# A change to a kernel

A Trainium2 kernel in raw Bass. Each change is traced through the code before it is run; then its result is given, and at the end why.

## The inputs

From the reference program:

~~~python
D_MODEL = 1024
BATCH = 1
SEQ = 1024
DEPTH = 1
HEAD_DIM = 64
DIL_GROUPS = ((128, 1), (512, 4), (2048, 16))
N_DIL_GROUPS = 3
A_HEADS_PER_GROUP = 4
A_HEADS = N_DIL_GROUPS * A_HEADS_PER_GROUP
A_WIDTH = A_HEADS * HEAD_DIM
A_OUT = A_HEADS_PER_GROUP * HEAD_DIM
SB_HEADS = 8
SB_WIDTH = SB_HEADS * HEAD_DIM
BLOCK = 128
ROPE_THETA = 10000.0
MEM_LEN = 256
X_HEADS = 4
X_HEAD_DIM = 128
X_WIDTH = X_HEADS * X_HEAD_DIM
D_FF = ((8 * D_MODEL // 3 + 127) // 128) * 128
CONV_WIDTH = 3
EPS = 1e-6
IN_COLS = 3 * A_WIDTH + 3 * SB_WIDTH + 2 * D_MODEL
CHUNK = 64
N_META = 16
Q_BLOCK = 128
NEG_INF = -1e30
ROPE_BASE = 10000.0
FOX_HEADS = 8
FOX_HEAD_DIM = D_MODEL // (2 * FOX_HEADS)
FOX_WIDTH = FOX_HEADS * FOX_HEAD_DIM
MLA_HEADS = 8
MLA_NOPE_DIM = 64
MLA_ROPE_DIM = 32
MLA_V_DIM = D_MODEL // (2 * MLA_HEADS)
MLA_Q_RANK = D_MODEL // 4
MLA_KV_RANK = D_MODEL // 8
MLA_QK_DIM = MLA_NOPE_DIM + MLA_ROPE_DIM
MLA_WIDTH = MLA_HEADS * MLA_V_DIM
D_IN = sum(IN_SPLITS)
def setup_inputs(seed=0):
    out = dict(first_inputs(seed))
    for name, value in second_inputs(seed + 1).items():
        if name != "x":
            out[name + "_2"] = value
    return out
def setup_inputs(seed=0):
    import zlib
    import numpy as np
    out = dict(_drawn_inputs(seed))
    spreads = {}
    factors = {'ln_mix_g': 3.94,
     'b_gate': 8.0,
     'ln_x_g': 8.0,
     'ln_mem_g': 8.0,
     'q_norm_2': 6.078,
     'kv_norm_2': 3.896,
     'ln_ffn_g': 5.76,
     'conv_b': 6.079}
    for name, (base, spread) in spreads.items():
        noise = np.random.default_rng([zlib.crc32(name.encode()), seed]).standard_normal(out[name].shape)
        drawn = base * np.exp(spread * noise) if base else spread * noise
        out[name] = __import__('jax').numpy.asarray(drawn.astype(out[name].dtype))
    for name, factor in factors.items():
        out[name] = (out[name] * factor).astype(out[name].dtype)
    return out
~~~

## The kernel

This version passes the check below. Parts that the changes do not touch are left out, as marked.

~~~python
from contextlib import ExitStack
import concourse.bass as bass
from concourse import mybir
F32 = mybir.dt.float32
F32R = mybir.dt.float32r
BF16 = mybir.dt.bfloat16
ACT = mybir.ActivationFunctionType
ALU = mybir.AluOpType
AX_X = mybir.AxisListType.X
P = 128
D = 1024
C = D // P
T = 1024
NT = T // P
HALF = 512
MEM = 256
META = 16
HD = 64
# ... lines 19 to 34 left out
CQ, CKV, KR, MGATE = 2056, 2312, 2440, 2472
class Stage:
    def __init__(self, prev, iters, jobs, units, tiles):
        self.iters, self.jobs, self.units, self.tiles = iters, jobs, units, tiles
# ... lines 39 to 52 left out
    def done(self, i, k):
        kind = self.jobs[k]
        if kind == "w":
            return True, self.w0 + i * self.tiles + self.jobs[:k + 1].count("w")
# ... lines 57 to 63 left out
    def tile(self, i, w):
        return self.w0 + i * self.tiles + w
# ... lines 66 to 74 left out
NUP = 2 * D_FF // P
V_BGATE = 7 * C
V_CONVW = V_BGATE + 2 * C
# ... lines 78 to 83 left out
    out, unit = [], 0
# ... lines 85 to 112 left out
def pair_order():
    out, unit = [("kvm", 0), ("vtm", 1)], 2
# ... lines 115 to 122 left out
    def second(h, x, riders):
        nonlocal n
        half, j = blocks[x]
        emit("p2", h, half, j, n)
# ... lines 127 to 131 left out
        if n >= LAG + 1:
            out.append(("pv",) + (lambda m: (m // 14,) + blocks[m % 14] + (m,))(n - LAG - 1))
# ... lines 134 to 149 left out
    for m in range(28 - LAG, 28):
        out.append(("pv", 1) + blocks[m % 14] + (m,))
    assert unit == 58
    return out
LAG = 3
ROWS = 126
def x_order():
    out, unit = [], 0
# ... lines 158 to 162 left out
    assert unit == X_UNITS
    return out
X_UNITS = 16
def program(nc, a, out):
# ... lines 167 to 199 left out
    NTILES = last.w0 + last.iters * last.tiles
# ... lines 201 to 203 left out
    with ExitStack() as ctx:
        def sem(name):
            return ctx.enter_context(nc.semaphore(name))
        def sb(name, shape, dt=F32, where=ctx):
            return where.enter_context(nc.sbuf_tensor(name, shape, dt))
# ... lines 209 to 301 left out
        with ExitStack() as s:
# ... lines 303 to 315 left out
            mtL = [sb(f"maxT_low{h}", [NT, P], F32R, s) for h in range(2)]
            vtm = sb("vtm", [P, META], F32, s)
            uF = vtF = sb("uF", [P, T], F32, s)
            dF = sb("dF", [P, T], F32, s)
            with ExitStack() as s2:
                p32 = sb("probs", [P, 2, HALF], F32, s2)
                VH = sb("v_high", [P, NT + 1, MW], F32R, s2)
                VL = sb("v_low", [P, NT + 1, MW], F32R, s2)
# ... lines 324 to 329 stand in the diff
                    rope_m = sb("rope_m", [P, T + META], F32, s3)
        pX = [nc.alloc_sbuf_tensor_at(f"pX{n}", [P, 4, MEM], F32, offset=shift_at + n * T * 4) for n in range(2)]
        sQL = [nc.alloc_sbuf_tensor_at(f"sb_query_low{h}", [P, T], F32R, offset=h_at + (6 + h) * T * 4) for h in range(2)]
        over = [h_at]
        def over_h(name, shape):
            t_ = nc.alloc_sbuf_tensor_at(name, shape, F32R, offset=over[0])
            over[0] += shape[1] * 4
            assert over[0] <= h_at + C * T * 4
            return t_
        PH = [over_h(f"probs_high{n}", [P, HALF]) for n in range(4)]
        PL = [over_h(f"probs_low{n}", [P, HALF]) for n in range(4)]
# ... lines 341 to 351 left out
        c_landed = sem("c_landed")
        c_ready = sem("c_ready")
        x_landed = [sem(f"x_landed{n}") for n in range(4)]
        w_landed = [sem(f"w_landed{n}") for n in range(2)]
        w_high = sem("w_high_ready")
        w_ready = sem("w_ready")
        tile_done = sem("tile_done")
        job_done = sem("job_done")
        job_free = [sem(f"job_free{n}") for n in range(2)]
        unit_done = sem("unit_done")
        unit_free = [sem(f"unit_free{n}") for n in range(4)]
        n_row, n_var, n_fin, n_keep = (
            sem(x) for x in ("n_rstd_row_ready", "n_second_variance", "n_fin_step", "n_kept"))
        n_sq, sq_used, n_std, n_rs, n_tmp, n_hi, n_lo = (
            sem(x) for x in ("n_square", "n_square_used", "n_std", "n_rstd", "n_scaled", "n_high", "n_low"))
        spilled = sem("residual_spilled")
        a_q, a_row, a_pv, a_dve, a_y = (
            sem(x) for x in ("a_qk_ready", "a_shift_ready", "a_prob_used", "a_dve_step", "a_y_ready"))
        y_high, y_low, reloaded, g_t, g_h, g_m = (
            sem(x) for x in ("y_high_ready", "y_low_ready", "residual_reloaded", "mix_ready", "mix_high_ready",
                             "mix_low_ready"))
        w_part = sem("w_part_landed")
        x_neg, x_exp, x_rs, x_scl, x_pv, x_oh, x_ol = (
            sem(x) for x in ("x_minus_max_ready", "x_exp_done", "x_sums_inverted", "x_probs_scaled", "x_prob_used",
                             "x_out_high_ready", "x_out_low_ready"))
        f_tap = sem("conv_taps_done")
        f_c, f_c1, f_act, f_prod, f_hi, f_lo = (
            sem(x) for x in ("conv_started", "conv_tap1", "silu_done", "act_ready", "act_high_ready",
                             "act_low_ready"))
        l_dve, l_act, l_cs, l_hl, l_spill = (
            sem(x) for x in ("decay_dve_step", "decay_act_step", "decay_scanned", "decay_split", "decay_spilled"))
        k_set, kx_in = sem("second_block_set"), [sem(f"key_rows_landed{h}") for h in range(2)]
# ... lines 384 to 389 stand in the diff
            sem(x) for x in ("f_q_high_ready", "f_k_high_ready", "f_k_low_ready", "f_qk_parts_ready"))
        p_rows = [sem(f"p_rows_landed{h}") for h in range(2)]
        rope2_in, q_nope, k_nope, r_dve, q_rot, q_rh, m_qk = (
            sem(x) for x in ("rope2_landed", "q_nope_ready", "k_nope_ready", "rope_dve_step", "q_rope_ready",
                             "q_rope_high_ready", "m_qk_parts_ready"))
        o_high, o_low, g_rows = sem("o_high_ready"), sem("o_low_ready"), sem("gain_rows_landed")
        k_out = [sem(f"kept_out{n}") for n in range(4)]
        y_done, y_sq, y_std, y_rs, y_scaled = (
            sem(x) for x in ("y_block_done", "y_squared", "y_std", "y_rstd", "y_scaled"))
        y_taken = [sem(f"y_taken{n}") for n in range(2)]
        y_lan = sem("residual_by_token_landed")
        out_ready, out_stored = sem("out_ready"), [sem(f"out_stored{n}") for n in range(2)]
        a_swap, a_turn, a_vfree = (sem(x) for x in ("a_swapped_ready", "a_values_turned", "a_values_taken"))
        a_rows = [sem(f"a_row_landed{n}") for n in range(2)]
        rope_in = sem("rope_tables_landed")
        s_abs, s_e, s_l, s_sp, s_tri, s_acc, s_pv, s_zero = (
            sem(x) for x in ("sb_minus_abs", "sb_exp", "sb_log", "sb_softplus_ready", "sb_sums_done",
                             "sb_carry_ready", "sb_weights_used", "sb_carry_zeroed"))
        s_hi, s_lo, s_qh, s_kh, s_set = (
            sem(x) for x in ("sb_soft_high_ready", "sb_soft_low_ready", "sb_query_high_ready", "sb_key_high_ready",
                             "sb_constants_set"))
        masks_cast = sem("masks_cast")
        def wait_done(eng, st, i, k):
            w, v = st.done(i, k)
            eng.wait_ge(tile_done if w else job_done, v)
# ... lines 415 to 418 left out
        def wait_unit_freed(eng, st, i, u):
            eng.wait_ge(unit_free[st.bank(u)], st.units_before(i, u) + 1)
        def wait_bank(eng, st, i, u):
            eng.wait_ge(unit_free[st.bank(u)], st.units_before(i, u))
# ... lines 423 to 445 left out
        NORM = {}
# ... lines 447 to 455 left out
        def norm_act(act, name):
            st, src, width, _, d, dst, sq_, nrm_ = NORMS[name]
            call, base, split = NORM[name]
            cs, nt, rows = src.shape[1], max(width // P, 1), min(width, P)
            if base:
                act.wait_ge(sq_used, base)
            if sq_ is nrm_:
                act.wait_ge(n_lo, split)
# ... lines 464 to 473 left out
            nc.scalar.activation(std[0:rows, 0:nt], norm_sum[0:rows, 0:2 * nt:2], ACT.Sqrt,
                                 scale=1.0 / d, bias=eps[0:rows, :]).then_inc(n_std, 1)
            if name == "fin":
                act.wait_ge(n_var, 1)
                nc.scalar.activation(fin_t[:, 3, :], fin_t[:, 2, :], ACT.Sqrt, scale=1.0 / d, bias=eps[:, :])\
# ... lines 479 to 482 left out
        def norm_sums(pe, name, c):
            st, src, width, _, d, dst, sq_, nrm_ = NORMS[name]
            call, base, split = NORM[name]
            cs, nt, rows = src.shape[1], max(width // P, 1), min(width, P)
            pe.wait_ge(n_sq, base + c + 1)
            for t in range(nt):
                mm = nc.tensor.matmul(norm_sum[0:rows, 2 * t:2 * t + 2], sq_[c % 2][:, t * rows:(t + 1) * rows],
# ... lines 490 to 492 left out
        def norm_pe(pe, name, first=0):
            st, src, width, _, d, dst, sq_, nrm_ = NORMS[name]
            call, base, split = NORM[name]
            cs, nt, rows = src.shape[1], max(width // P, 1), min(width, P)
# ... lines 497 to 501 left out
            for t in range(nt):
                mm = nc.tensor.matmul(norm_row[:, t * rows:(t + 1) * rows],
                                      rstd[0:rows, t:t + 1].broadcast_to([rows, P]), ident[0:rows, 0:rows],
                                      start=True, stop=True)
            mm.then_inc(n_row, 1)
        def norm_dve(dve, name):
            st, src, width, g_, d, dst, sq_, nrm_ = NORMS[name]
            call, base, split = NORM[name]
            cs, nt, rows = src.shape[1], max(width // P, 1), min(width, P)
# ... lines 511 to 522 left out
            else:
                nc.vector.reciprocal(rstd[0:rows, 0:nt], std[0:rows, 0:nt]).then_inc(n_rs, 1)
            dve.wait_ge(n_row, call + 1)
            R = norm_row[:, 0:width]
            def low(c):
                dve.wait_ge(n_hi, split + c + 1)
                nc.vector.tensor_tensor(dst[1][:, c, :], nrm_[c % 2][:, 0:width],
                                        dst[0][:, c, :].bitcast(F32), ALU.subtract).then_inc(n_lo, 1)
            if split:
                dve.wait_ge(n_lo, split)
            for c in range(cs):
                if c >= 2:
                    dve.wait_ge(n_lo, split + c - 1)
# ... lines 536 to 554 left out
        def dense(pe, st, i, k, w, xh, xl, kc=C, width=T, ready=None, at=0, step=P, meta=None, parts=None,
                  last_half=None):
            slot = (st.w0 + w) % 2
# ... lines 558 to 560 left out
            if meta is not None:
                if ready is not None:
# ... lines 563 to 569 left out
            for h0 in range(0, width, HALF):
                n = min(HALF, width - h0)
                if last_half is not None and h0:
                    pe.wait_ge(*last_half)
                for c in range(kc):
                    if ready is not None and h0 == 0:
# ... lines 576 to 578 left out
            return mm.then_inc(tile_done if st.jobs[k] == "w" else job_done, 1)
        def dense2(pe, st, i, k, w, ready, parts=None):
# ... lines 581 to 583 left out
            for c in range(C):
                pe.wait_ge(parts or n_lo, ready + c + 1)
                for x in range(2):
                    slot, cs = (st.w0 + w + x) % 2, slice(c * P, (c + 1) * P)
# ... lines 588 to 590 left out
                    if c == C - 1:
                        mm.then_inc(tile_done, 1)
        def update(pe, st, i, k0, w0, xh, xl, kc, norm=None, last_half=None):
            per = C // kc
            for f in range(C):
                dense(pe, st, i, k0 + f, w0 + f // per, xh, xl, kc=kc, at=(f % per) * P, step=per * P,
# ... lines 597 to 599 left out
        def add_update(dve, st, i, k0, behind_first=None):
# ... lines 601 to 606 left out
        def load_parts(sp, st, i, w, before, parts):
            slot = (st.w0 + w) % 2
            sp.wait_ge(w_ready, st.tile(i, w) - 1)
            sp.nop(nofuse=True)
            for dst, src in parts[:-1]:
                sp.dma_start(dst(w_raw[slot]), src).then_inc(w_part, 16)
            sp.wait_ge(w_part, (before + len(parts) - 1) * 16)
            sp.nop(nofuse=True)
            dst, src = parts[-1]
            sp.dma_start(dst(w_raw[slot]), src).then_inc(w_landed[slot], 16)
        def cols(first, n, chunks=1, step=P):
            return lambda t: t[:, 0:chunks * step].rearrange("p (c n) -> p c n", c=chunks)[:, :, first:first + n]
        def load_tile(sp, st, i, w, *parts):
            slot = (st.w0 + w) % 2
            if not (isinstance(i, int) and st.tile(i, w) < 2):
                sp.wait_ge(w_ready, st.tile(i, w) - 1)
                sp.nop(nofuse=True)
            for first, n, src in parts:
                kc = src.shape[1]
                sp.dma_start(w_raw[slot][:, first:first + kc * n].rearrange("p (c n) -> p c n", c=kc),
                             src).then_inc(w_landed[slot], 16 // len(parts))
# ... lines 628 to 630 left out
        XS, NM, KV, NX, SB = st_load, st_nmem, st_kv, st_nmix, st_sb
        SBU = sb_units()
        sb_first = lambda n: (SBU[n][2] % 4) * P if SBU[n][2] // 4 == SBU[n][1] else 0
        G0, G, G1, F0, FFN, F1, GT0, GT, FOX, LAT, MLA, OUT = (
            st_g0, st_g, st_g1, st_f0, st_ffn, st_f1, st_gt0, st_gt, st_fox, st_lat, st_mla, st_out)
        by_chunk = lambda n: a[n].rearrange("l (c p) n -> (l p) c n", p=P)
        w_ba, w_bb, w_o, w_xq, w_xo, w_up, w_dn, w_in2, w_uq, w_o2 = (by_chunk(n) for n in (
            "w_branch_a", "w_branch_b", "w_out", "w_xq", "w_xo", "w_up", "w_down", "w_in_2", "w_uq_2", "w_out_2"))
# ... lines 639 to 644 stand in the diff
        x_turn = {w[1:3]: w[3] for w in XO if w[0] == "t"}
        x_score = {w[1:3]: w[3] for w in XO if w[0] == "s"}
        last_p1 = [max(w[4] for w in a_order() if w[:2] == ("p1", h)) for h in range(2)]
        mt_unit = [w[2] for w in a_order() if w[0] == "mt"]
        @block.sync
        def _(sp):
            sp.dma_start(consts[:, :, :], a["consts"][:, 0:2, :]).then_inc(c_landed, 16)
            sp.dma_start(sums_w[:, :, :], a["consts"][:, 2:4, :]).then_inc(c_landed, 16)
            sp.dma_start(masks_raw[:, :], a["masks"]).then_inc(c_landed, 16)
# ... lines 654 to 665 left out
            for n in range(2):
                load_tile(sp, KV, 0, n, (0, P, w_xkv[:, :, n * X_WIDTH:n * X_WIDTH + P]))
            with sp.Fori(1, KV.iters) as i:
                load_tile(sp, KV, i, 0, (0, P, w_xkv[:, :, bass.ds(i * P, P)]))
                load_tile(sp, KV, i, 1, (0, P, w_xkv[:, :, bass.ds(i * P + X_WIDTH, P)]))
            for p in range(2):
                A = st_a[p]
                for g in range(A_GROUPS):
                    for n, first in enumerate((QA, KA, VA)):
                        col = first + g * 256 + p * P
                        load_tile(sp, A, 0, 3 * g + n, (0, P, w_in[:, :, col:col + P]))
# ... lines 677 to 682 left out
            with sp.Fori(0, SB.iters) as i:
                for q in range(2):
                    for n, first in enumerate((QB, KB, VB)):
                        load_tile(sp, SB, i, 3 * q + n, (0, P, w_in[:, :, bass.ds(i * 256 + first + q * P, P)]))
            def gate_tile(st, i, w, n, first):
                load_tile(sp, st, i, w, (0, P, w_in[:, :, bass.ds(n * P + first, P)]))
            def branch_tile(st, i, w, n):
                load_parts(sp, st, i, w, n, [
                    (cols(0, P, 2), w_ba[:, :, bass.ds(n * P, P)]),
# ... lines 692 to 695 left out
            with sp.Fori(0, G.iters) as i:
                gate_tile(G, i, 0, i + 1, GA)
                load_tile(sp, G, i, 1, (0, D, w_o[:, bass.ds(i, 1), :]))
                gate_tile(G, i, 2, i + 1, GB)
                branch_tile(G, i, 3, i + 1)
            load_tile(sp, G1, 0, 0, (0, D, w_o[:, C - 1:C, :]))
            for p in range(2):
                for h in range(2):
                    col = (2 * p + h) * P
                    load_tile(sp, st_x[p], 0, h, (0, P, w_xq[:, :, col:col + P]))
                for x in range(2):
                    load_tile(sp, st_x[p], 0, 2 + x, (0, HALF, w_xo[:, 2 * p:2 * p + 2, x * HALF:(x + 1) * HALF]))
            def up_tile(st, i, w, n, k):
                load_tile(sp, st, i, w, (0, P, w_up[:, :, bass.ds(n * 256 + ((k // 2) * P + (k % 2) * D_FF), P)]))
            def down_tiles(st, i, w, n):
                for x in range(2):
                    load_tile(sp, st, i, w + x, (0, HALF, w_dn[:, bass.ds(n * 2, 2), x * HALF:(x + 1) * HALF]))
            for k in range(4):
                up_tile(F0, 0, k, 0, k)
            with sp.Fori(0, FFN.iters) as i:
# ... lines 716 to 719 left out
            down_tiles(F1, 0, 0, FFN.iters)
            def gt_tiles(st, i, n):
                load_tile(sp, st, i, 0, (0, P, w_in2[:, :, bass.ds(n * P + FGATE, P)]))
                load_tile(sp, st, i, 1, (0, P, w_in2[:, :, bass.ds(n * P + MGATE, P)]))
# ... lines 724 to 730 left out
            with sp.Fori(1, GT.iters) as i:
                gt_tiles(GT, i, i + 1)
            load_parts(sp, st_log, 0, 0, C, [(cols(0, 8, C), w_in2[:, :, FLOG:FLOG + 8])])
            def fox_tiles(pb):
                for n, first in enumerate((FQ, FK, FV)):
                    col = first + pb * P
                    load_tile(sp, FOX, pb // 2, 3 * (pb % 2) + n, (0, P, w_in2[:, :, col:col + P]))
            def maxima_rows(st, pb, rows):
                for h in range(2):
                    unit = [w[-1] for w in PO if w[:2] == ("mt", h)][0]
                    wait_unit_freed(sp, st, (pb % 4) // 2, 58 * (pb % 2) + unit)
                    for row_, part in ((rows[h][0], mtH), (rows[h][1], mtL)):
                        sp.dma_start(row_.bitcast(F32).rearrange("o (a b) -> o a b", b=P),
                                     part[h][:, :].bitcast(F32)).then_inc(p_rows[h], 16)
            fox_tiles(0)
            sp.wait_ge(k_set, 1)
            sp.wait_ge(l_spill, 32)
            for pb in range(4):
                sp.wait_ge(unit_done, FOX.unit(pb // 2, 58 * (pb % 2)))
                for h in range(2):
                    sp.dma_start(KX[h][HD:HD + 2, :].bitcast(F32), scratch_c[:, 2 * pb + h:2 * pb + h + 1, :]
                                 .rearrange("a b c -> a (b c)")).then_inc(kx_in[h], 16)
                if pb < 3:
                    fox_tiles(pb + 1)
                maxima_rows(FOX, pb, [(QX[h][ROWS:ROWS + 1, :], QX[h][ROWS + 1:ROWS + 2, :]) for h in range(2)])
            load_parts(sp, LAT, 0, 0, C, [
                (cols(HD, 32, C), w_in2[:, :, KR:KR + 32]), (cols(96, 16, C), w_in2[:, :, KR + 16:KR + 32]),
                (cols(112, 16, C), w_in2[:, :, KR:KR + 16])])
            load_tile(sp, LAT, 0, 1, (0, P, w_in2[:, :, CKV:CKV + P]))
            sp.wait_ge(p_o, 5)
            sp.dma_start(rope_m[:, :], a["rope_m"]).then_inc(rope2_in, 16)
            for x in range(2):
                load_tile(sp, LAT, 0, 2 + x, (0, P, w_in2[:, :, CQ + x * P:CQ + (x + 1) * P]))
            def mla_tiles(pb):
                for h in range(2):
                    n, m = 2 * (pb % 2) + h, 2 * pb + h
                    uq = lambda f, w: w_uq[:, :, m * 96 + f:m * 96 + f + w]
                    load_parts(sp, MLA, pb // 2, n, 3 * m + C + 2, [
                        (cols(0, 96, 2), uq(0, 96)), (cols(96, 16, 2), uq(80, 16)), (cols(112, 16, 2), uq(64, 16)),
                        (lambda t: t[:, 256:384], w_ukv[:, m * P:(m + 1) * P])])
# ... lines 771 to 775 left out
            for n in range(16):
                load_tile(sp, OUT, 0, n, (0, D, w_o2[:, n % C:n % C + 1, :]))
# ... lines 778 to 786 left out
        def _(pool):
            def split(slot, n):
                pool.nop(nofuse=True)
                nc.gpsimd.tensor_copy(WH[slot][:, :], w_raw[slot][:, :]).then_inc(w_high, 1)
                pool.wait_ge(w_high, n + 1)
                nc.gpsimd.tensor_tensor(WL[slot][:, :], w_raw[slot][:, :], WH[slot][:, :].bitcast(F32),
                                        ALU.subtract).then_inc(w_ready, 1)
            for slot in range(2):
                pool.wait_ge(w_landed[slot], 16)
                split(slot, slot)
            def tiles(first, last):
                with pool.Fori(first // 2, last // 2) as i:
                    for slot in range(2):
                        pool.wait_ge(w_landed[slot], i * 16 + 16)
                        pool.wait_ge(tile_done, i * 2 + (slot - 1))
                        split(slot, i * 2 + slot)
            ahead = SB.w0 + 2
            tiles(2, ahead)
            with pool.Fori(0, SB.iters) as i:
                for q in range(2):
                    for k in range(3):
                        n, slot = ahead + 3 * q + k, (ahead + 3 * q + k) % 2
                        pool.wait_ge(w_landed[slot], i * 48 + 16 * (n // 2 + 1))
                        pool.wait_ge(tile_done, i * 6 + (n - 1))
                        split(slot, i * 6 + n)
                    n0 = i * 48 + (24 * q + 4)
                    for n in range(24):
                        c0 = sb_first(n)
                        pool.wait_ge(s_sp, n0 + (n + 1))
                        if n >= 3:
                            pool.wait_ge(s_tri, n0 + (n - 2))
                        else:
# ... lines 819 to 825 stand in the diff
                split(0, NTILES - 1)
        @block.scalar
        def _(act):
            for k in range(11):
                wait_done(act, XS, 0, k)
                src = pair[XS.slot(k)]
                if k < 8:
                    dst = hT[:, :, k * P:(k + 1) * P]
# ... lines 834 to 842 left out
            with act.Fori(0, KV.iters) as i:
                wait_done(act, KV, i, 0)
                act.nop(nofuse=True)
                nc.scalar.activation(xkT[:, i, :], pair[KV.slot(0)][:, 0:MEM], ACT.Copy).then_inc(job_free[KV.slot(0)], 1)
                wait_done(act, KV, i, 1)
                act.nop(nofuse=True)
# ... lines 849 to 854 left out
            for p in range(2):
# ... lines 856 to 877 left out
                for what in a_order():
# ... lines 879 to 887 left out
                    if what[0] != "p2":
                        continue
# ... lines 890 to 896 left out
                    nc.scalar.activation(pA[m % 3][:, 0:w], bank[A.bank(unit)][:, 0:w], ACT.Exp,
                                         scale=HD ** -0.5).then_inc(unit_free[A.bank(unit)], 1)
            act.wait_ge(a_y, 2)
            with act.Fori(0, SB.iters) as i:
                for q in range(2):
# ... lines 902 to 904 left out
                    for h in range(2):
                        for o in (0, HD):
                            nc.scalar.activation(sQ[h][o:o + HD, :], pair[SB.slot(J)][HD * h:HD * h + HD, :],
                                                 ACT.Copy, scale=HD ** -0.5).then_inc(s_qh, 1)
# ... lines 909 to 915 left out
                    for n in range(24 + 2):
                        if n < 24:
# ... lines 918 to 926 left out
                            act.nop(nofuse=True)
                            nc.scalar.activation(x, bank[SB.bank(U + n)][:, c0:HALF], ACT.Abs).then_inc(s_abs, 1)
                            act.wait_ge(s_abs, n0 + n + 1)
                            nc.scalar.activation(x, x, ACT.Exp, scale=-1.0).then_inc(s_e, 1)
                            act.wait_ge(s_e, n0 + n + 1)
                            nc.scalar.activation(x, x, ACT.Ln, bias=1.0).then_inc(s_l, 1)
                        if n >= 2:
# ... lines 934 to 941 left out
                            nc.scalar.activation(aS[m % 3][:, c0:HALF], bank[b][:, c0:HALF], ACT.Exp)\
                                .then_inc(unit_free[b], 1)
                    act.wait_ge(s_pv, n0 + 24)
                    act.nop(nofuse=True)
# ... lines 946 to 956 left out
            def gates(st, i, k, n, x):
                wait_done(act, st, i, k)
                act.wait_ge(g_m, n + 1)
                act.nop(nofuse=True)
# ... lines 961 to 968 left out
            with act.Fori(0, G.iters) as i:
# ... lines 970 to 973 left out
            for p in range(2):
                X = st_x[p]
                for h in range(2):
                    wait_done(act, X, 0, h)
                    nc.scalar.activation(qX[h][:, :], pair[X.slot(h)], ACT.Copy, scale=P ** -0.5)\
                        .then_inc(job_free[X.slot(h)], 1)
                def exponentials(h, u):
# ... lines 981 to 985 left out
                    for x in range(2):
                        t = 2 * u + x
                        r = nc.scalar.activation(pX[u // 2][:, t % 4, :], bank[b][:, x * MEM:(x + 1) * MEM], ACT.Exp,
                                                 bias=mX[h][:, t:t + 1], accum_out=sX[h][:, t:t + 1])
                        r.then_inc(x_exp if x == 0 else unit_free[b], 1)
                    wait_unit_freed(act, X, 0, unit)
                    nc.scalar.sem_inc(x_exp, 1)
                def turned(h, half):
                    unit, m = x_turn[h, half], 4 * p + 2 * h + half
# ... lines 995 to 997 left out
                    nc.scalar.activation(pT[2 * half][:, :], bank[X.bank(unit)], ACT.Copy)\
                        .then_inc(unit_free[X.bank(unit)], 1)
                def out_high(h, half):
                    hs = slice(half * HALF, (half + 1) * HALF)
                    act.wait_ge(x_pv, 4 * p + 2 * h + half + 1)
# ... lines 1003 to 1018 left out
            def activations(st, i, job, n):
                def start(x, v):
# ... lines 1021 to 1023 left out
                    act.nop(nofuse=True)
# ... lines 1025 to 1028 left out
                    act.nop(nofuse=True)
                    nc.scalar.activation((cv if v else cg)[x][:, :], up[2 * x + v][:, :], ACT.Identity,
                                         scale=vecs[:, bass.ds(n * 2 + (V_CONVW + 2 * NUP + ft), 1)],
# ... lines 1032 to 1047 left out
            with act.Fori(0, FFN.iters) as i:
# ... lines 1049 to 1055 left out
            with act.Fori(0, GT.iters) as i:
                for x in range(2):
                    wait_done(act, GT, i, x)
                    act.nop(nofuse=True)
# ... lines 1060 to 1063 left out
            nc.scalar.activation(lx[:, :], lx[:, :], ACT.Exp).then_inc(l_act, 1)
# ... lines 1065 to 1070 left out
            def values_high(st, i, k, pb):
                wait_done(act, st, i, k)
                act.wait_ge(p_pv, pb * 28 + 4)
# ... lines 1074 to 1076 left out
            def attend_act(st, i, q, pb, scale, k_u):
                U = 58 * q
                def numerators(h):
                    act.wait_ge(p_pv, pb * 28 + (14 * (h + 1) + 4))
                    nc.scalar.activation(uF[HD * h:HD * h + HD, :], pair[st.slot(k_u + h)][HD * h:HD * h + HD, :],
                                         ACT.Copy).then_inc(p_u, 1)
                    act.wait_ge(p_u, pb * 2 + (h + 1))
                    act.wait_ge(p_den, pb * 2 + (h + 1))
                    nc.scalar.sem_inc(job_free[st.slot(k_u + h)], 1)
                for what in PO:
                    if what[0] == "p2":
                        _, h, half, j, n, unit = what
                        b = st.bank(U + unit)
                        c0 = (j % 4) * P if j >= 0 and j // 4 == half else 0
# ... lines 1091 to 1096 stand in the diff
                        nc.scalar.activation(p32[0:rows, n % 2, c0:HALF], src, ACT.Exp, scale=scale)\
                            .then_inc(unit_free[b], 1)
                        if n == 14 + LAG:
                            numerators(0)
                numerators(1)
            for n in range(4):
                act.wait_ge(k_out[n], 32)
            with act.Fori(0, FOX.iters) as i:
                for q in range(2):
                    J, pb, U = 6 * q, i * 2 + q, 58 * q
                    wait_done(act, FOX, i, J)
                    for h in range(2):
                        for o in (0, HD):
                            nc.scalar.activation(QS[h][o:o + HD, :], pair[FOX.slot(J)][HD * h:HD * h + HD, :],
                                                 ACT.Copy, scale=HD ** -0.5).then_inc(f_qh, 1)
                    wait_done(act, FOX, i, J + 1)
                    wait_unit(act, FOX, i, U)
                    for h in range(2):
                        rows = slice(HD * h, HD * h + HD)
                        for src, cs in ((bank[FOX.bank(U)][rows, 0:META], slice(T, T + META)),
                                        (pair[FOX.slot(J + 1)][rows, :], slice(0, T))):
                            nc.scalar.activation(KS[h][0:HD, cs], src, ACT.Copy).then_inc(f_kh, 1)
                    wait_done(act, FOX, i, J + 2)
                    act.wait_ge(p_o, pb + 1)
                    nc.scalar.activation(vtF[:, :], pair[FOX.slot(J + 2)], ACT.Copy)\
                        .then_inc(job_free[FOX.slot(J + 2)], 1)
                    values_high(FOX, i, J + 3, pb)
                    attend_act(FOX, i, q, pb, 1.0, J + 4)
            act.wait_ge(p_o, 5)
            wait_done(act, LAT, 0, 1)
            nc.scalar.activation(lat[:, 2, 0:T], pair[LAT.slot(1)], ACT.Copy).then_inc(job_free[LAT.slot(1)], 1)
            wait_unit(act, LAT, 0, 1)
            nc.scalar.activation(lat[:, 2, T:T + META], bank[LAT.bank(1)][:, 0:META], ACT.Copy)\
                .then_inc(unit_free[LAT.bank(1)], 1)
            for x in range(2):
                wait_done(act, LAT, 0, 2 + x)
                nc.scalar.activation(lat[:, x, 0:T], pair[LAT.slot(2 + x)], ACT.Copy).then_inc(job_free[LAT.slot(2 + x)], 1)
            for x in range(1, 4):
                wait_freed(act, LAT, 0, x)
# ... lines 1136 to 1140 left out
            with act.Fori(0, MLA.iters) as i:
# ... lines 1142 to 1158 left out
            act.wait_ge(p_pv, 8 * 28 + 4)
# ... lines 1160 to 1166 left out
            def stds(first, n):
                act.wait_ge(y_sq, first + n)
                nc.scalar.activation(std[:, first:first + n], fin_t[:, 1, first:first + n], ACT.Sqrt,
                                     scale=1.0 / D, bias=eps[:, :]).then_inc(y_std, 1)
# ... lines 1171 to 1181 left out
            for b in range(4):
                if b < 3:
                    act.wait_ge(y_done, 4 + b)
                else:
                    act.wait_ge(tile_done, OUT.tile(0, 16))
# ... lines 1187 to 1190 left out
        def _(dve):
# ... lines 1192 to 1204 left out
            for free in (s_abs, s_e, s_l, s_sp, s_tri, s_acc, s_pv, s_hi, s_lo):
                nc.vector.sem_inc(free, 4)
            for free, n in ((g_m, 1), (f_lo, 2), (p_pv, 4), (p_lo, 2), (p_o, 1)):
                nc.vector.sem_inc(free, n)
# ... lines 1209 to 1215 left out
            dve.wait_ge(tile_done, KV.w0 + KV.iters * KV.tiles)
# ... lines 1217 to 1223 left out
            def rope(A, p, k, dst, g):
# ... lines 1225 to 1230 left out
                for to, rows in dst:
                    r = nc.vector.tensor_tensor(to[rows, :].rearrange("p (r a) -> p r a", r=dil),
                                                rot1[rows, :].rearrange("p (a r) -> p r a", r=dil),
                                                rot2[rows, :].rearrange("p (a r) -> p r a", r=dil), ALU.subtract)
                link(r)
                nc.vector.sem_inc(a_q, 1)
# ... lines 1237 to 1245 left out
            def maxima(A, h, g, u, unit):
# ... lines 1247 to 1259 left out
                r.then_inc(unit_free[A.bank(unit)], 1)
            def turned(A, p, h, unit):
                wait_unit(dve, A, 0, unit)
                nc.vector.tensor_scalar(mtA[h][:, :], bank[A.bank(unit)][0:24, 0:P], -1.0, None, ALU.mult)\
                    .then_inc(unit_free[A.bank(unit)], 1)
# ... lines 1265 to 1274 left out
            def gather(A, k, h, g):
# ... lines 1276 to 1286 left out
                nc.vector.sem_inc(job_free[A.slot(k)], 1)
            q_dst = lambda g: [(qA[g][h], slice(HD * h, HD * h + HD)) for h in range(2)]
            k_dst = lambda g: [(kA[g], slice(0, P))]
            for p in range(2):
# ... lines 1291 to 1316 left out
                nc.vector.sem_inc(a_y, 1)
# ... lines 1318 to 1326 left out
            def carry(n0, n):
                h, half, j, chain, step_ = SBU[n]
# ... lines 1329 to 1334 left out
                else:
                    nc.vector.sem_inc(s_acc, 1)
# ... lines 1337 to 1339 left out
            nc.vector.sem_inc(s_set, 1)
            with dve.Fori(0, SB.iters) as i:
                for q in range(2):
# ... lines 1343 to 1345 left out
                    for h in range(2):
                        rows = slice(HD * h, HD * h + HD)
                        r = nc.vector.scalar_tensor_tensor(sQL[h][rows, :], pair[SB.slot(J)][rows, :], HD ** -0.5,
                                                           sQ[h][rows, :].bitcast(F32), ALU.mult, ALU.subtract)
# ... lines 1350 to 1398 left out
            with dve.Fori(0, G.iters) as i:
# ... lines 1400 to 1405 left out
            for p in range(2):
# ... lines 1407 to 1413 left out
                def scaled(h, u):
# ... lines 1415 to 1418 left out
                    for t in (2 * u, 2 * u + 1):
                        probs = pX[u // 2][:, t % 4, :]
                        r = nc.vector.tensor_scalar(probs, probs, rX[h][:, t:t + 1], None, ALU.mult)
                    r.then_inc(x_scl, 1)
                def turned(h, half):
                    unit, m = x_turn[h, half] + 1, 4 * p + 2 * h + half
# ... lines 1425 to 1427 left out
                    nc.vector.tensor_copy(pT[2 * half + 1][:, :], bank[X.bank(unit)])\
                        .then_inc(unit_free[X.bank(unit)], 1)
                def out_low(h, half):
                    hs, m = slice(half * HALF, (half + 1) * HALF), 4 * p + 2 * h + half
# ... lines 1432 to 1434 left out
                    if half:
                        dve.wait_ge(x_ol, m + 1)
                        nc.vector.sem_inc(job_free[X.slot(2 + h)], 1)
# ... lines 1438 to 1465 left out
            def taps(n, x, v):
# ... lines 1467 to 1470 left out
                w0 = vecs[:, bass.ds(n * 2 + (V_CONVW + ft), 1)]
# ... lines 1472 to 1474 left out
                nc.vector.scalar_tensor_tensor(c_[:, 2:T], src[:, 0:T - 2], w0, c_[:, 2:T], ALU.mult, ALU.add)\
# ... lines 1476 to 1495 left out
            with dve.Fori(0, FFN.iters) as i:
# ... lines 1497 to 1506 left out
            for src, dst in ((bank[LG.bank(0)][0:8, 0:META], lz[:, 0:META]), (pair[LG.slot(0)][0:8, :], lz[:, META:])):
# ... lines 1508 to 1512 left out
                r.then_inc(unit_free[LG.bank(0)] if src.shape[1] == META else job_free[LG.slot(0)], 1)
            wait_freed(dve, LG, 0, 0)
            nc.vector.sem_inc(l_dve, 1)
# ... lines 1516 to 1545 left out
            def attend_dve(st, i, q, pb, out_chunk):
                U = 58 * q
                def denominators(h, k_u):
                    dve.wait_ge(p_pv, pb * 28 + (14 * (h + 1) + 4))
# ... lines 1550 to 1553 left out
                for what in PO:
                    if what[0] == "vtm":
# ... lines 1556 to 1559 left out
                        nc.vector.tensor_copy(dst(VH), src).then_inc(p_vm, 1)
                        dve.wait_ge(p_vm, pb + 1)
                        nc.vector.tensor_tensor(dst(VL), src, dst(VH).bitcast(F32), ALU.subtract)\
                            .then_inc(unit_free[b], 1)
                    elif what[0] == "lo":
                        n = what[1]
                        half, j = BLOCKS[n % 14]
                        c0 = (j % 4) * P if j >= 0 and j // 4 == half else 0
                        rows = META if j < 0 else P
# ... lines 1569 to 1575 stand in the diff
                            denominators(0, k_u)
                    elif what[0] in ("p1", "p1m"):
                        h, unit = what[1], what[-1]
                        b = st.bank(U + unit)
                        wait_unit(dve, st, i, U + unit)
                        if what[0] == "p1m":
                            r = nc.vector.tensor_reduce(m3[h][:, :, 2:3].rearrange("p a b -> p (a b)"),
                                                        bank[b][:, 0:P].rearrange("p (n c) -> p n c", n=NT), AX_X, ALU.max)
# ... lines 1584 to 1587 left out
                        r.then_inc(unit_free[b], 1)
# ... lines 1589 to 1592 left out
                    elif what[0] == "mt":
# ... lines 1594 to 1599 left out
                        nc.vector.tensor_tensor(mtL[h][:, :], src, mtH[h][:, :].bitcast(F32), ALU.subtract)\
                            .then_inc(unit_free[b], 1)
# ... lines 1602 to 1610 left out
            for x in range(2):
                wait_freed(dve, GT, GT.iters - 1, x)
            with dve.Fori(0, FOX.iters) as i:
                for q in range(2):
                    J, pb, U = 6 * q, i * 2 + q, 58 * q
                    x = pair[FOX.slot(J)]
# ... lines 1617 to 1620 left out
                    r.then_inc(job_free[FOX.slot(J)], 1)
                    wait_freed(dve, FOX, i, J)
                    b = FOX.bank(U)
                    for h in range(2):
                        rows = slice(HD * h, HD * h + HD)
                        dve.wait_ge(f_kh, pb * 4 + (2 * h + 2))
                        for src, cs in ((bank[b][rows, 0:META], slice(T, T + META)),
                                        (pair[FOX.slot(J + 1)][rows, :], slice(0, T))):
                            r = nc.vector.tensor_tensor(KS[h][HD:P, cs], src, KS[h][0:HD, cs].bitcast(F32), ALU.subtract)
                        r.then_inc(f_kl, 1) if h == 0 else r.then_inc(job_free[FOX.slot(J + 1)], 1)
                        if h == 0:
                            dve.wait_ge(f_kl, pb + 1)
                        else:
                            wait_freed(dve, FOX, i, J + 1)
                        nc.vector.tensor_copy(KX[h][0:HD, :], KS[h][0:HD, :]).then_inc(f_qk, 1)
                    wait_done(dve, FOX, i, J + 2)
                    wait_unit(dve, FOX, i, U)
                    nc.vector.tensor_copy(vtm[:, :], bank[b][:, META:2 * META]).then_inc(unit_free[b], 1)
                    low_values(FOX, i, J + 3, pb)
                    attend_dve(FOX, i, q, pb, (i * 2 + q, J + 4))
# ... lines 1641 to 1643 left out
            for src, wait_, lo, n in ((bank[LAT.bank(0)], wait_unit, T, META), (pair[LAT.slot(0)], wait_done, 0, T)):
                wait_(dve, LAT, 0, 0)
                nc.vector.tensor_tensor(uF[R0:R1, 0:n], src[R0:R1, 0:n], rope_m[R0:R1, lo:lo + n], ALU.mult)
                nc.vector.tensor_tensor(dF[R0:R1, 0:n], src[R1:R2, 0:n], rope_m[R1:R2, lo:lo + n], ALU.mult)\
                    .then_inc(unit_free[LAT.bank(0)] if n == META else job_free[LAT.slot(0)], 1)
                if n == META:
                    wait_unit_freed(dve, LAT, 0, 0)
                else:
                    wait_freed(dve, LAT, 0, 0)
# ... lines 1653 to 1666 left out
            nc.vector.sem_inc(q_rot, 1)
# ... lines 1668 to 1675 left out
            rt1, rt2 = dF, p32[:, :, :].rearrange("p a b -> p (a b)")
            with dve.Fori(0, MLA.iters) as i:
                for q in range(2):
# ... lines 1679 to 1713 left out
                    r.then_inc(unit_free[b], 1)
# ... lines 1715 to 1727 left out
            for b in range(2, 4):
                if b < 3:
                    dve.wait_ge(y_done, b + 1)
                else:
                    dve.wait_ge(tile_done, OUT.tile(0, 8))
# ... lines 1733 to 1746 left out
        def _(pe):
# ... lines 1748 to 1758 left out
            with pe.Fori(0, KV.iters) as i:
# ... lines 1760 to 1762 left out
                s_ = (KV.w0 + 1) % 2
# ... lines 1764 to 1770 left out
                mm.then_inc(tile_done, 1)
# ... lines 1772 to 1870 left out
            with pe.Fori(0, SB.iters) as i:
                for q in range(2):
# ... lines 1873 to 1876 left out
                    def scores(n):
                        h, half, j, chain, step = SBU[n]
# ... lines 1879 to 1891 left out
                    def sums(n):
                        h, half, j, chain, step = SBU[n]
# ... lines 1894 to 1907 left out
                    def products(n):
                        h, half, j, chain, step = SBU[n]
# ... lines 1910 to 1949 left out
            pe.wait_ge(g_m, G.iters + 2)
# ... lines 1951 to 1997 left out
            pe.wait_ge(f_lo, FFN.iters * 2 + 4)
# ... lines 1999 to 2014 left out
            def attend_pe(st, i, q, pb, first_pass, second_pass, m_q, m_k, k_v, k_u, ready):
# ... lines 2016 to 2020 left out
                for what in PO:
# ... lines 2022 to 2049 left out
                    elif what[0] == "p2":
                        _, h, half, j, n, unit = what
# ... lines 2052 to 2055 left out
                        ks, rows = (slice(T, T + META), META) if j < 0 else (slice(j * P, (j + 1) * P), P)
# ... lines 2057 to 2061 left out
                    elif what[0] == "pv":
                        _, h, half, j, n = what
# ... lines 2064 to 2068 left out
                        pe.wait_ge(p_lo, pb * 28 + (n + 3))
                        c0 = (j % 4) * P if j >= 0 and j // 4 == half else 0
                        vc = slice(0, P) if h == 0 else slice(HD, MW)
                        rows, t = (META, NT) if j < 0 else (P, j)
# ... lines 2073 to 2076 left out
                        nc.tensor.matmul(o, VL[0:rows, t, vc], ph, start=False, stop=(j == 3 + 4 * half)).then_inc(p_pv, 1)
# ... lines 2078 to 2082 left out
            with pe.Fori(0, FOX.iters) as i:
                for q in range(2):
                    J, pb, U = 6 * q, i * 2 + q, 58 * q
                    dense(pe, FOX, i, J, 3 * q, NH, NL)
                    wait_bank(pe, FOX, i, U)
                    dense(pe, FOX, i, J + 1, 3 * q + 1, NH, NL, meta=(bank[FOX.bank(U)], 0))
                    dense(pe, FOX, i, J + 2, 3 * q + 2, NH, NL, meta=(bank[FOX.bank(U)], META, unit_done))
                    wait_freed(pe, FOX, i, J + 2)
# ... lines 2091 to 2098 left out
            for x in range(4):
                if x < 2:
                    wait_bank(pe, LAT, 0, x)
# ... lines 2102 to 2133 left out
            for g in range(2):
                for c in range(C):
# ... lines 2136 to 2150 left out
                    mm.then_inc(tile_done, 1)
# ... lines 2152 to 2154 left out
def vectors(inputs):
    import numpy as np
    cols = [np.asarray(inputs[n]).reshape(-1, P).T for n in (
# ... lines 2158 to 2171 left out
        np.eye(P, dtype=np.float32),
# ... lines 2173 to 2203 left out
~~~

## The check

Each version is built for the chip and then run in the instruction-level simulator with its race detector on. The run must end, and the outputs must be finite and agree with the reference within bounds. A version can fail by a data race, a semaphore race, a deadlock, NaN or inf, wrong values, a read of memory that it has not written, or a refusal by the build. The simulator fills memory that was never written with NaN and refuses most reads of bytes that still belong to an earlier tile.

## Change 1, to the kernel above

~~~diff
--- before.py
+++ after.py
@@ -324,6 +324,7 @@
                 with ExitStack() as s3:
                     KS = [sb(f"key_parts{h}", [P, T + META], F32R, s3) for h in range(2)]
                     KX = [sb(f"key_rows{h}", [P, T + META], F32R, s3) for h in range(2)]
+                    more_probs = sb("more_probs", [P, 2, HALF], F32, s3)
                 with ExitStack() as s3:
                     kMh = [sb(f"kM_high{h}", [P, T + META], F32R, s3) for h in range(2)]
                     kMl = [sb(f"kM_low{h}", [P, T + META], F32R, s3) for h in range(2)]
@@ -384,6 +385,7 @@
         p_neg, p_turned, p_pv, p_den, p_u, p_dve, p_o, p_v = (
             sem(x) for x in ("p_minus_max_ready", "p_maxT_ready", "p_prob_used", "p_denominator_ready",
                              "p_numerator_ready", "p_dve_step", "p_out_ready", "p_v_ready"))
+        p_hi = sem("p_high_cast")
         p_exp, p_lo, p_vh, p_vm = (
             sem(x) for x in ("p_exp_done", "p_low_ready", "p_v_high_ready", "p_meta_v_high_ready"))
         f_qh, f_kh, f_kl, f_qk = (
@@ -639,6 +641,10 @@
         w_ukv = a["w_ukv_2"].rearrange("l p n -> (l p) n")
         f_job = lambda k: k if k == 0 else 8 + k
         PO, XO = pair_order(), x_order()
+        probs_of = lambda n: p32[:, n % 4, :] if n % 4 < 2 else more_probs[:, n % 4 - 2, :]
+        def block_part(n):
+            half, j = BLOCKS[n % 14]
+            return (META if j < 0 else P), ((j % 4) * P if j >= 0 and j // 4 == half else 0)
         BLOCKS = [(hf, j) for hf in range(2) for j in range(-1, 4 + 4 * hf)]
         P2_UNIT = [w[-1] for w in PO if w[0] == "p2"]
         p1_last = [max(w[-1] for w in PO if w[0] == "p1" and w[1] == h) for h in range(2)]
@@ -819,7 +825,29 @@
                             pool.wait_ge(s_tri, n0)
                         pool.nop(nofuse=True)
                         nc.gpsimd.tensor_copy(spH[n % 3][:, c0:HALF], xS[n % 4][:, c0:HALF]).then_inc(s_hi, 1)
-            tiles(ahead + 12, NTILES)
+            third = FOX.w0 + 2
+            def one(n):
+                pool.wait_ge(w_landed[n % 2], 16 * (n // 2 + 1))
+                pool.wait_ge(tile_done, n - 1)
+                split(n % 2, n)
+            assert third % 2 == 1
+            tiles(ahead + 12, third - 1)
+            one(third - 1)
+            with pool.Fori(0, FOX.iters) as i:
+                for q in range(2):
+                    for k in range(3):
+                        n, slot = third + 3 * q + k, (third + 3 * q + k) % 2
+                        pool.wait_ge(w_landed[slot], i * 48 + 16 * (n // 2 + 1))
+                        pool.wait_ge(tile_done, i * 6 + (n - 1))
+                        split(slot, i * 6 + n)
+                    for n in range(28):
+                        rows, c0 = block_part(n)
+                        pool.wait_ge(p_exp, i * 56 + (28 * q + n + 1))
+                        pool.wait_ge(p_pv, i * 56 + (28 * q + n + 1))
+                        pool.nop(nofuse=True)
+                        nc.gpsimd.tensor_copy(PH[n % 4][0:rows, c0:HALF], probs_of(n)[0:rows, c0:HALF]).then_inc(p_hi, 1)
+            one(third + 12)
+            tiles(third + 13, NTILES)
             if NTILES % 2:
                 pool.wait_ge(w_landed[0], 16 * (NTILES // 2 + 1))
                 pool.wait_ge(tile_done, NTILES - 2)
@@ -1091,6 +1119,18 @@
                         rows = META if j < 0 else P
                         src = bank[b][0:rows, c0:HALF]
                         wait_unit(act, st, i, U + unit)
+                        if st is FOX:
+                            if n >= 4:
+                                act.wait_ge(p_lo, pb * 28 + (n - 1))
+                            else:
+                                act.wait_ge(p_lo, pb * 28 + 2)
+                            nc.scalar.activation(probs_of(n)[0:rows, c0:HALF], src, ACT.Exp, scale=scale)\
+                                .then_inc(unit_free[b], 1)
+                            wait_unit_freed(act, st, i, U + unit)
+                            nc.scalar.sem_inc(p_exp, 1)
+                            if n == 14 + LAG:
+                                numerators(0)
+                            continue
                         act.wait_ge(p_pv, pb * 28 + (n + 1))
                         nc.scalar.activation(PH[n % 4][0:rows, c0:HALF], src, ACT.Exp, scale=scale).then_inc(p_exp, 1)
                         act.wait_ge(p_lo, pb * 28 + (n + 1))
@@ -1569,7 +1609,10 @@
                         unit = P2_UNIT[n]
                         wait_unit_freed(dve, st, i, U + unit)
                         dve.wait_ge(p_pv, pb * 28 + (n + 1))
-                        nc.vector.tensor_tensor(PL[n % 4][0:rows, c0:HALF], p32[0:rows, n % 2, c0:HALF],
+                        if st is FOX:
+                            dve.wait_ge(p_hi, pb * 28 + (n + 1))
+                        probs = probs_of(n)[0:rows, c0:HALF] if st is FOX else p32[0:rows, n % 2, c0:HALF]
+                        nc.vector.tensor_tensor(PL[n % 4][0:rows, c0:HALF], probs,
                                                 PH[n % 4][0:rows, c0:HALF].bitcast(F32), ALU.subtract)\
                             .then_inc(p_lo, 1)
                         if n == 14 + LAG:
~~~

### Trace

1. Hunks in order.
 - Hunk 1 adds `more_probs`, [128, 2, 512] fp32, 4096 bytes per partition, beside `KS` and `KX`.
 - Hunk 2 adds semaphore `p_hi`.
 - Hunk 3 adds `probs_of` (four slots, two in `p32` and two in `more_probs`) and `block_part`.
 - Hunk 4 rewrites Pool's program: plain tiles up to FOX, a FOX loop of 3 splits and 28 casts to `PH` per pair block, then the rest.
 - Hunk 5 gives ACT in FOX one Exp per block, then a wait on its unit and a `sem_inc` of `p_exp`.
 - Hunk 6 makes DVE wait for `p_hi` and read `probs_of(n)`.

2. Space. `KS` and `KX` are four tensors of 1040*4 = 4160 bytes, 16640 in all; with `more_probs` 20736. The sibling stack holds `kMh`, `kMl` and `rope_m`, 5*4160 = 20800. The new stack stays 64 bytes below its sibling, so the peak does not move.

3. Does `more_probs` overlap `rope_m` while in use? If both stacks start at one base, offset 16640 is where both begin. `rope_m` is loaded after `sp.wait_ge(p_o, 5)`. The preset is 1 and each FOX block adds one, so 5 means block 3's output is made. The denominators for that output wait for all the block's `p_pv`, each product waited for `p_lo`, and each low part waited for `p_hi`. The Pool and DVE reads are therefore finished. This closes on that `p_o` wait.

4. Slot reuse on ACT. `p_lo` is preset to 2, so after low part m of block pb it holds pb*28 + m + 3. At n = 4 the wait is pb*28 + 3: low part 0 done. At n = 27 it is pb*28 + 26: low part 23 done. For n < 4 the wait pb*28 + 2 covers the whole previous block. Each low part waited for `p_hi` of its own n, so Pool's read of the slot is also over. Since 28 % 4 = 0, the slots line up between blocks.

5. Pool's cast. `p_exp` gets one increment per n, after `wait_unit_freed`, so Exp n has completed. Pool's wait, i*56 + 28q + n + 1, matches. `p_pv` is preset to 4, so the same number means product n-4 is done, which frees `PH[n % 4]`. Both operands are in SBUF; the fp32 source and F32R destination have the form Pool already uses in `split`. The first cast is behind ACT's `k_out` waits through `p_exp`. The rows and columns of `block_part` equal those ACT writes and DVE reads.

6. Entry into MLA. Its first Exp into `p32` waits `p_lo` >= 113, low part 110 overall. The last FOX user of `p32` slot 0 is 108. For n = 1 the wait 114 covers everything. No stale read is left there.

7. Parity of the tile split. The passing tail handles odd NTILES with slot 0. From FOX on there are 12 + 4 + 8 + 16 = 40 tiles, so `FOX.w0` has NTILES' parity. The printed stages before it have even tile counts except the single `st_log` tile (3 in G0 plus 1 in G1 give 4, and 9 in each of the two A passes give 18), so `FOX.w0` is odd and the assert holds. `tiles(ahead + 12, third - 1)` has even bounds, and `one(third - 1)` is slot 0.

8. Pool splits against PE and SP, W = `FOX.w0`. Block 0: Pool splits W+2, W+3, W+4 and then casts. The last needs `tile_done` >= W+3, that is, block 0's value projection done, which PE issues before attention. SP loads W+3 to W+5 through `fox_tiles(1)` before `maxima_rows(FOX, 0, ...)`; the load of W+5 needs `w_ready` >= W+4, met by the split of W+3. Block 0 goes through.

9. Middle block, pb = 1: Pool splits W+5, W+6, W+7. SP's `fox_tiles(2)` supplies W+6 and W+7 before `maxima_rows` of block 1. The load of W+8 needs W+6 split, which Pool does before its casts. Block 2 is alike: W+8, W+9, W+10 are split, with `fox_tiles(3)` issued ahead of the maxima rows.

10. Last block, i = 1, q = 1: the index is i*6 + third + 3 + k = W+11, W+12, W+13. FOX owns 12 tiles, W to W+11. So W+12 and W+13 are LAT tiles 0 and 1, and Pool waits for their `w_landed` before any cast of block 3. Who loads them, and when?

11. In SP, for pb = 3, `if pb < 3: fox_tiles(pb + 1)` issues nothing. Then `maxima_rows(FOX, 3, ...)` runs `wait_unit_freed` on the "mt" unit of h = 0 and then of h = 1. Only after the loop comes `load_parts(sp, LAT, 0, 0, ...)`, which loads W+12. Pool therefore cannot reach cast 0 of block 3 before the h = 1 "mt" unit of block 3 has been freed.

12. Can that unit be freed with no cast? DVE frees it while walking `PO` in order, and PE produces it while walking the same list. The exact positions are in left-out lines of `pair_order`. What is printed: `second(h, x, riders)` emits a "p2" with riders, and emits "pv" for n - LAG - 1 once n >= 4. Since `second` can take riders, part of head 1's first-pass work most plausibly rides, and its "mt" stands, among head 0's 14 second-pass steps. That places the second "mt" after some "lo" or "pv" of head 0.

13. With that order the cycle is complete.
 - DVE at "lo" 0 waits `p_hi` >= pb*28 + 1 = 85.
 - Cast 0 of block 3 would supply 85, but Pool is at `w_landed` for W+12.
 - SP would load W+12, but waits for DVE to free the h = 1 "mt" unit, which is behind "lo" 0 in DVE's order.
 - PE's product 0 waits `p_lo` for that same low part, and ACT stops at n = 4.

 Pool's former `tiles(ahead + 12, NTILES)` never held a low part back, so no such edge existed before. Only an order with both "mt" units ahead of every "lo" and "pv" would escape it.

14. Is the SB loop's shape proof against this? There Pool also splits two tiles ahead, but SP's SB and following gate loads show no wait on attention units. FOX differs by `maxima_rows`.

15. Weighing. Space, slot reuse, cast operands, parity and semaphore counts all close. The remaining fault is the lookahead in the last FOX block: Pool needs LAT's tile before it makes the casts that SP's route to that load depends on. It does not depend on timing, only on where the second "mt" stands in `PO`. No data race was found ahead of it. The forecast is a deadlock in FOX pair block 3.

Verdict before the run: it deadlocks (chance of passing: 9 in 100).

### Result

The version deadlocked.

~~~text
DeadlockException: Deadlock detected!
simulate(): machine quiescent with 12 timeline(s) still parked — deadlock:
  Core 0: DVE waits for PL, PL waits for SP, SP waits for ACT, ACT waits for PE, PE waits for DVE.
  The program has branches, so an instruction said to be still to come may never run.
  Core 0: DVE is stuck at I-7003 (TensorTensor, kernel.py:1615): p_high_cast (Sem173) is 84 and must be >= 85. PL I-1225 (TensorCopy, kernel.py:848) adds 1 on each pass of its loop, and PL is stuck in that loop at I-1400; 55 more instructions would add to it.
  Core 0: PL is stuck at I-1400 (EventSemaphore, just before kernel.py:796): w_landed1 (Sem107) is 1312 and must be >= 1328. SP I-570 (DMACopy, kernel.py:618) would add 16, but comes 6 instructions after I-562, where SP is stuck; 13 more instructions would add to it.
  Core 0: SP is stuck at I-562 (DMACopy, kernel.py:749): unit_free3 (Sem118) is 103 and must be >= 107. ACT I-3551 (Activation, kernel.py:1127) adds 1 on each pass of its loop, and ACT is stuck in that loop at I-3817; 57 more instructions would add to it.
  Core 0: ACT is stuck at I-3817 (RegisterAlu, just before k
~~~

## Trying a fix

Steps 10 to 13 found it. Pool's `w_landed1` stands at 1312, short of the 1328 for LAT tile 0. SP's `unit_free3`, 103 against 107, is the block 3 wait ahead of that load, and DVE's `p_high_cast` stays at 84. Both LAT loads must precede `maxima_rows`.

~~~diff
--- before.py
+++ after.py
@@ -759,9 +759,10 @@
                 if pb < 3:
                     fox_tiles(pb + 1)
+                else:
+                    load_parts(sp, LAT, 0, 0, C, [
+                        (cols(HD, 32, C), w_in2[:, :, KR:KR + 32]), (cols(96, 16, C), w_in2[:, :, KR + 16:KR + 32]),
+                        (cols(112, 16, C), w_in2[:, :, KR:KR + 16])])
+                    load_tile(sp, LAT, 0, 1, (0, P, w_in2[:, :, CKV:CKV + P]))
                 maxima_rows(FOX, pb, [(QX[h][ROWS:ROWS + 1, :], QX[h][ROWS + 1:ROWS + 2, :]) for h in range(2)])
-            load_parts(sp, LAT, 0, 0, C, [
-                (cols(HD, 32, C), w_in2[:, :, KR:KR + 32]), (cols(96, 16, C), w_in2[:, :, KR + 16:KR + 32]),
-                (cols(112, 16, C), w_in2[:, :, KR:KR + 16])])
-            load_tile(sp, LAT, 0, 1, (0, P, w_in2[:, :, CKV:CKV + P]))
             sp.wait_ge(p_o, 5)
             sp.dma_start(rope_m[:, :], a["rope_m"]).then_inc(rope2_in, 16)
~~~

The loads of W+12 and W+13 need only the splits of W+10 and W+11, which Pool makes before the casts of block 3 and which wait on block 3's projections at most. Load order and the `w_part` counts stay the same. The new risk is SP waiting earlier than before, but the middle blocks load ahead in the same way. A fault in the handover to MLA could still have been hidden; the printed counts there close. Chance of passing: 87 in 100.

The patched version passed the check.

The run confirms that the deadlock is gone and that no other fault shows in the check; it was not run on a chip. The patch cures the fault and keeps the whole change. It gives up issuing block 3's maxima rows ahead of the two LAT loads and their waits. "Both LAT loads must precede" is too strong: with its last pass peeled, Pool could split W+12 and W+13 after the casts.

## Why change 1 failed

The rule comes from the code, and the message confirms it: Pool's stream is in order, so a `w_landed` wait placed ahead of the casts holds every later cast, whichever stage owns that tile. Before the change no low part in FOX waited for a cast on Pool, so its lookahead into LAT could stall without holding attention. These are real semaphore waits inside the program, so by the code a chip would hang too (not run).

The trace in hindsight. Steps 10 to 13 decided it, and they hold. The recount gives 20736 and 20800 bytes, and 40 tiles from FOX on.

Step 12 guessed at left-out `pair_order` lines for the place of the second "mt"; SP parked in block 3's maxima rows, with Pool short of cast 0, confirms that not all the frees it needs come before that cast. Step 13 named only DVE as SP's supplier. The message names ACT first, since four frees of bank 3 are missing. Step 7 rested on left-out tile counts; tile 165 in slot 1 settles that W is odd. The patched version settles the doubts about space, slot reuse and `p_lo` counts only as far as the simulator checks them.

To carry over. When work that attention depends on is queued behind a loader's lookahead on one in-order engine, check every block, and the last one above all: find which stage owns the tiles looked ahead to, and whether their loads are issued before any wait that needs the queued work.
